# A change to a kernel

A Trainium2 kernel in raw Bass. Each change is traced through the code before it is run; then its result is given, and at the end why.

## The inputs

From the reference program:

~~~python
D_MODEL = 1024
BATCH = 1
SEQ = 1024
DEPTH = 2
DEC_BATCH = 1
DEC_SEQ = 32
PAST_LEN = 256
CHUNK = 64
N_AB_LAYERS = (DEPTH + 1) // 2
N_C_LAYERS = DEPTH // 2
A_WIDTH = D_MODEL // 2
B_WIDTH = D_MODEL // 2
B_GROUPS = 8
B_HEAD_DIM = B_WIDTH // B_GROUPS
GMLP_CHUNK = 128
CONV_A_WIDTH = 31
C_WIDTH = D_MODEL
CONV_C_WIDTH = 3
D_FF = 2816
CONV_F_WIDTH = 3
EPS = 1e-6
kernel_name = "hybrid_streaming_conv_gmlp_encoder_step"
_drawn_inputs = setup_inputs
def setup_inputs(seed: int = 0) -> dict:
    key = jax.random.key(seed)
    ks = jax.random.split(key, 24)
    nrm = jax.random.normal
    f32 = jnp.float32
    d = D_MODEL
    return {
        "x_prompt": nrm(ks[0], (BATCH, SEQ, d), f32),
        "x_sample": nrm(ks[1], (DEC_BATCH, DEC_SEQ, d), f32),
        "state_conv_a": 0.5 * nrm(ks[2], (N_AB_LAYERS, DEC_BATCH, CONV_A_WIDTH - 1, A_WIDTH), f32),
        "state_conv_c": nrm(ks[3], (N_C_LAYERS, DEC_BATCH, CONV_C_WIDTH - 1, C_WIDTH), f32),
        "state_ffn": nrm(ks[4], (DEPTH, DEC_BATCH, CONV_F_WIDTH - 1, D_FF), f32),
        "norm_mix": 1.0 + 0.05 * nrm(ks[5], (DEPTH, d), f32),
        "norm_ffn": 1.0 + 0.05 * nrm(ks[6], (DEPTH, d), f32),
        "norm_final": 1.0 + 0.05 * nrm(ks[7], (d,), f32),
        "w_in_ab": nrm(ks[8], (N_AB_LAYERS, d, 2 * A_WIDTH + 2 * B_WIDTH), f32) * d ** -0.5,
        "conv_a_w": nrm(ks[9], (N_AB_LAYERS, CONV_A_WIDTH, A_WIDTH), f32) * CONV_A_WIDTH ** -0.5,
        "conv_a_b": 0.02 * nrm(ks[10], (N_AB_LAYERS, A_WIDTH), f32),
        "ln_a_g": 1.0 + 0.05 * nrm(ks[11], (N_AB_LAYERS, A_WIDTH), f32),
        "ln_a_b": 0.02 * nrm(ks[12], (N_AB_LAYERS, A_WIDTH), f32),
        "ln_v_g": 1.0 + 0.05 * nrm(ks[13], (N_AB_LAYERS, B_WIDTH), f32),
        "ln_v_b": 0.02 * nrm(ks[14], (N_AB_LAYERS, B_WIDTH), f32),
        "ws_b": nrm(ks[15], (N_AB_LAYERS, B_GROUPS, GMLP_CHUNK, GMLP_CHUNK), f32) * GMLP_CHUNK ** -0.5,
        "bs_b": 1.0 + 0.05 * nrm(ks[16], (N_AB_LAYERS, B_GROUPS, GMLP_CHUNK), f32),
        "w_out_ab": nrm(ks[17], (N_AB_LAYERS, A_WIDTH + B_WIDTH, d), f32) * (A_WIDTH + B_WIDTH) ** -0.5,
        "w_in_c": nrm(ks[18], (N_C_LAYERS, d, 3 * C_WIDTH), f32) * d ** -0.5,
        "conv_c_w": nrm(ks[19], (N_C_LAYERS, CONV_C_WIDTH, C_WIDTH), f32) * CONV_C_WIDTH ** -0.5,
        "w_out_c": nrm(ks[20], (N_C_LAYERS, C_WIDTH, d), f32) * C_WIDTH ** -0.5,
        "w_up": nrm(ks[21], (DEPTH, d, 2 * D_FF), f32) * d ** -0.5,
        "conv_f_w": nrm(ks[22], (DEPTH, CONV_F_WIDTH, D_FF), f32) * CONV_F_WIDTH ** -0.5,
        "w_down": nrm(ks[23], (DEPTH, D_FF, d), f32) * D_FF ** -0.5,
    }
def setup_inputs(seed=0):
    import zlib
    import numpy as np
    out = dict(_drawn_inputs(seed))
    spreads = {}
    factors = {'conv_a_b': 2.819, 'ln_a_b': 5.895, 'ln_v_b': 3.01}
    for name, (base, spread) in spreads.items():
        noise = np.random.default_rng([zlib.crc32(name.encode()), seed]).standard_normal(out[name].shape)
        drawn = base * np.exp(spread * noise) if base else spread * noise
        out[name] = __import__('jax').numpy.asarray(drawn.astype(out[name].dtype))
    for name, factor in factors.items():
        out[name] = (out[name] * factor).astype(out[name].dtype)
    return out
~~~

## The kernel

This version passes the check below. Parts that the changes do not touch are left out, as marked.

~~~python
import numpy as np
import concourse.bass as bass
from concourse import mybir
from contextlib import ExitStack
F32 = mybir.dt.float32
F32R = mybir.dt.float32r
ALU = mybir.AluOpType
ACT = mybir.ActivationFunctionType
P = 128
D = 1024
SEQ = 1024
DEC = 32
DFF = 2816
AW = 512
TAPS_A = 31
EPS = 1e-6
KD = D // P
SAMPLE = SEQ
COLS = SEQ + DEC
# ... lines 20 to 22 left out
GAP = 2
GAP_COLS = COLS + GAP
ROW_TILES = 9
FF_TILES = DFF // P
FF_BLOCKS = FF_TILES // 2
# ... lines 28 to 44 left out
AB_SLABS = 24
# ... lines 46 to 51 left out
AB_JOBS = 40
# ... lines 53 to 60 left out
C_JOBS = C_UPS + 24
KP = KD // 2
HALF = COLS // 2
PART = HALF // 2
HALF_PROMPT = SEQ - HALF
X_B11, X_T1, X_B21, X_B22, X_T2, X_T3, X_T4 = (HALF * i for i in range(7))
X_B12 = X_T1
KP_COLS = 7 * HALF
GROUPS = 7
# ... lines 70 to 72 left out
UNITS = []
# ... lines 74 to 77 left out
FF_DONE = 2 * FF_BLOCKS * GROUPS + 8 * FF_BLOCKS
FF_EVAC = 2 * FF_BLOCKS * 4 + 8 * FF_BLOCKS
FIRST = ("pair", 0, 0)
# ... lines 81 to 86 left out
DONE0 = _starts(AB_JOBS, FF_DONE, C_JOBS)
# ... lines 88 to 98 left out
def group_done(p, b, q, i):
    return _unit_at(p, DONE0, GROUPS, 8, ("pair", b, q)) + i + 1
# ... lines 101 to 107 stand in the diff
    return _unit_at(p, EVAC0, 4, 8, ("pair", b, q)) + which
def down_read(p, b, m):
    return _unit_at(p, EVAC0, 4, 8, ("down", b)) + m + 1
def step_of(p, unit, i=0):
    return _unit_at(p, STEP0, GROUPS, 2, unit) + i - (0 if unit == FIRST else GROUPS - FIRST_ENTRIES)
def pos_of(p, unit, i=0):
    at = _unit_at(p, POS0, GROUPS, 4, unit) + (i if unit[0] == "pair" else 2 * i)
    return at - (0 if unit == FIRST else GROUPS - FIRST_POS)
def slab_of(p, unit, i=0):
    return _unit_at(p, SLAB0, 2, 2, unit) + i
def _tables():
    released, last_step = [], []
    after = []
# ... lines 121 to 132 left out
        for unit in UNITS:
# ... lines 134 to 146 left out
    at, after = DONE0[2], []
# ... lines 148 to 159 left out
LOADED = [16 * (1 + sum(raw_slot(i) == raw_slot(n) for i in range(n))) for n in range(N_SLABS)]
def evacuated(job):
    return job + 1 if job < JOB_V[0] else job - 7
def c_done(job):
# ... lines 164 to 173 stand in the diff
    with ExitStack() as ctx:
        place_at = [1152]
        def place(name, cols, dt=F32):
# ... lines 177 to 182 left out
        def sem(name):
            return ctx.enter_context(nc.semaphore(name))
        x, _ = place("x", KD * COLS)
        xs_hi, xs_hi_at = place("xs_hi", KP * KP_COLS, F32R)
        xs_lo, xs_lo_at = place("xs_lo", KP * KP_COLS, F32R)
# ... lines 188 to 193 left out
        r_rows, _ = place("r_rows", COLS)
        sumsq = r_rows
# ... lines 196 to 230 left out
        psum = ctx.enter_context(nc.psum_tensor("psum", [P, 8, 512], F32))
        def cst(name, at, n=1):
            at += OFF[name]
            return const[:, at:at + n] if at < AB_CONST else ab_const[:, at - AB_CONST:at - AB_CONST + n]
        x_t = x[:].rearrange("p (m n) -> p m n", m=KD)
# ... lines 236 to 245 left out
        GW = GAP_COLS + 2
        conv_in = [work[:, 0:GW], tail_hi[:, 0:GW]]
        conv_out = [work[:, GW:GW + GAP_COLS], tail_hi[:, GW:GW + GAP_COLS]]
        at = GW + GAP_COLS
        prod = [work[:, at:at + COLS], work[:, at + COLS:at + 2 * COLS]]
        factor = conv_in[0][:, 2:2 + COLS]
        c_factor = [prod[1], tail_hi[:, 2 * GW:2 * GW + COLS]]
        c_prod = [prod[0], tail_lo[:, 0:COLS]]
        slots_hi = overlay("slots_hi", act_hi_at, 0, 2 * COLS)
        slots_lo = overlay("slots_lo", act_lo_at, 0, 2 * COLS)
# ... lines 256 to 267 stand in the diff
        tmp = [work[:, i * COLS:(i + 1) * COLS] for i in range(2)]
        tap_prod = [raw[:, 2 * SLAB:2 * SLAB + AO_COLS], work[:, 2 * COLS:2 * COLS + AO_COLS]]
# ... lines 270 to 274 left out
        at = ROW_TILES * AW
# ... lines 276 to 284 left out
        def half(ap, i):
            return ap[:, i * HALF:(i + 1) * HALF]
        def xs(buf, kp, which, cols=HALF):
            at = kp * KP_COLS + which
            return buf[:, at:at + cols]
        def normed_tile(buf, m):
            return xs(buf, m // 2, X_B21 if m % 2 else X_B11, COLS)
        def ring(p, unit, i=0):
# ... lines 293 to 328 left out
        tile_done = sem("tile_done")
        tile_evacuated = sem("tile_evacuated")
        xg_hi_ready = sem("xg_hi_ready")
        xg_ready = sem("xg_ready")
        square_ready = sem("square_ready")
        squares_summed = sem("squares_summed")
# ... lines 335 to 337 left out
        r_spread = sem("r_spread")
# ... lines 339 to 355 left out
        early_sum = sem("early_sum")
# ... lines 357 to 377 left out
        silu_done = sem("silu_done")
# ... lines 379 to 384 stand in the diff
        t1_ready = sem("t1_ready")
        t2_ready = sem("t2_ready")
        t3_ready = sem("t3_ready")
        t4_ready = sem("t4_ready")
        part_copied = sem("part_copied")
# ... lines 390 to 392 left out
        stored = sem("stored")
        block = ctx.enter_context(nc.Block())
        @block.sync
        def _(sp):
            def load_slab(n):
                sp.dma_start(raw_at(n), slabs[n:n + 1, :, :].rearrange("s p n -> p (s n)")).then_inc(
                    raw_loaded[raw_slot(n)], 16)
            def load_slabs(first, end):
                for n in range(first, end):
                    before = n - 2 if n < AB_SLABS else n - 4
                    sp.wait_ge(weights_ready, LAST_STEP[before] + 1)
                    load_slab(n)
            def load_x(m):
                sp.dma_start(x_t[:, m, :], x_in[m * P:(m + 1) * P, :]).then_inc(x_loaded[m], 16)
            load_slab(0)
            gains = slice(OFF["gain"], OFF["gain"] + 5 * KD)
            sp.dma_start(const[:, gains], consts_in[:, gains]).then_inc(gains_loaded, 16)
# ... lines 410 to 413 left out
            sp.dma_start(ab_const, consts_in[:, AB_CONST:N_CONST]).then_inc(ab_const_loaded, 16)
            load_slabs(2, 4)
# ... lines 416 to 422 stand in the diff
            load_slabs(4, 14)
            sp.wait_ge(v_sample_ready, 2)
            sp.dma_start(v_out, lnv_g).then_inc(v_stored, 16)
            load_slabs(14, 18)
            sp.wait_ge(tile_evacuated, evacuated(JOB_S[3]))
            sp.wait_ge(v_stored, 16)
            sp.wait_ge(a_conv_done, 6)
# ... lines 430 to 462 left out
        def _(pe):
# ... lines 464 to 519 left out
            def phase_start(p):
                slab = SLAB0[p]
                early, late = (4, 6) if p == 0 else (0, 5)
                up_job(p, 0, slab, 0, fresh=True)
# ... lines 524 to 530 stand in the diff
                up_part(1, ring1, range(late, KD)).then_inc(tile_done, 1)
            def turn_v(c):
# ... lines 533 to 646 left out
            def first_pair(p):
                s = p // 2
                n = 2 * FF_BLOCKS * s
                def weights(i):
                    pe.wait_ge(weights_ready, step_of(p, FIRST, i) + 1)
# ... lines 652 to 655 left out
                def gate_tile(kps, first_bank, x_even, x_odd):
                    for kp in kps:
# ... lines 658 to 660 left out
                        last = block_product(a12, x_odd, first_bank, kp, False, kp == KP - 1)
                    last.then_inc(tile_done, 1)
                gate_tile(range(KP - 1), x_bank, X_B11, X_B21)
                pe.wait_ge(tile_evacuated, EVAC0[p])
# ... lines 665 to 671 stand in the diff
                    last = block_product(a21, X_B11, Z_BANK, kp, kp == 0, False)
                last.then_inc(tile_done, 1)
                pe.wait_ge(part_copied, 3 * n + 1)
                for kp in range(KP):
                    last = block_product(a21, X_B12, x_bank, kp, kp == 0, False)
                last.then_inc(tile_done, 1)
# ... lines 678 to 683 stand in the diff
                last.then_inc(tile_done, 1)
            def pair(p, b, q):
# ... lines 686 to 690 left out
                def weights(i):
                    pe.wait_ge(weights_ready, step_of(p, unit, i) + 1)
                    return ring(p, unit, i)
                def combined(ready):
                    if second:
                        pe.wait_ge(ready, KP * (s + 1))
# ... lines 697 to 774 left out
            for m in range(KD):
# ... lines 776 to 787 left out
                    last = down_tile(m % 2, slab, m % 2 * 4 + k, k, k, 4)
# ... lines 789 to 795 stand in the diff
                                            one[:], start=True, stop=True)
# ... lines 797 to 830 left out
        def _(pool):
# ... lines 832 to 838 left out
            def split_lo(step, slab, src):
                pool.wait_ge(weights_hi, step + 1)
                nc.gpsimd.tensor_tensor(w_lo[:, slab], src, w_hi[:, slab].bitcast(F32),
                                        ALU.subtract).then_inc(weights_ready, 1)
            def split_lo_halves(step, slab, src):
# ... lines 844 to 846 left out
                nc.gpsimd.tensor_tensor(w_lo[:, b], src[:, ENTRY:SLAB], w_hi[:, b].bitcast(F32),
                                        ALU.subtract).then_inc(weights_ready, 1)
            def lo(p, n):
                split_lo(LAST_STEP[n], plain_ring(p, n), raw_at(n))
            def entry_lo(p, b, q, *entries):
                for i in entries:
                    split_lo(step_of(p, ("pair", b, q), i), ring(p, ("pair", b, q), i), entry(p, b, q, i))
# ... lines 854 to 860 stand in the diff
                pool.wait_ge(mean_sq_ready, p + 1)
                nc.gpsimd.tensor_tensor(r_col[:, 0:ROW_TILES], mean_sq[:, 0:ROW_TILES], minus_half[:, 0:ROW_TILES],
                                        ALU.pow).then_inc(r_col_ready, 1)
            def pool_taps(c, first, end):
                for i in range(first, end):
# ... lines 866 to 875 left out
                    nc.gpsimd.tensor_tensor(pool_sum[c % 2], a, tap_prod[(POOL_TAPS * c + i) % 2],
                                            ALU.add).then_inc(a_pool_sum, 1)
            def row_rstd(n):
# ... lines 879 to 905 stand in the diff
                    else:
                        for i in range(2):
                            split_lo_halves(step_of(p, unit, i), ring(p, unit, i), raw_at(slab_of(p, unit, i)))
            lo(0, 0)
            lo(0, 1)
# ... lines 911 to 930 left out
            n0 = SLAB0[2]
# ... lines 932 to 963 left out
        def _(act):
# ... lines 965 to 976 left out
            def entry_hi(p, b, q, *entries):
                unit = ("pair", b, q)
                sums = 4 * ((2 * FF_BLOCKS - 1) * (p // 2) + 2 * b + q - 1)
                for i in entries:
                    act.wait_ge(tile_done, RELEASED[pos_of(p, unit, i) - RING])
                    if i in (0, 5) or unit == FIRST:
                        n = slab_of(p, unit, 1 if i == 0 or i == 1 else 0)
                        act.wait_ge(raw_loaded[raw_slot(n)], LOADED[n])
                    elif i > 1:
                        act.wait_ge(sums_ready, sums + (3, 2, 1, 0, 4)[i - 2])
                    nc.scalar.activation(w_hi[:, ring(p, unit, i)], entry(p, b, q, i),
                                         ACT.Copy).then_inc(weights_hi, 1)
            def hi(n):
                split_hi(0, n)
            def xg_high(p, m):
                nc.scalar.activation(hi_t[:, m, :], x_t[:, m, :], ACT.Identity,
                                     scale=cst("gain", p * KD + m)).then_inc(xg_hi_ready, 1)
# ... lines 994 to 997 left out
            def tap_products(c, first, end):
                for i in range(first, end):
# ... lines 1000 to 1007 left out
                    nc.scalar.activation(tap_prod[(POOL_TAPS * c + i) % 2], a_in[c][:, k:k + AO_COLS], ACT.Identity,
                                         scale=cst("conv_a_w", c * TAPS_A + k)).then_inc(a_tap_product, 1)
# ... lines 1010 to 1063 left out
            def v_norm():
                act.wait_ge(neg_mean_ready, 1)
                for t in reversed(range(ROW_TILES)):
                    n = P if t < 8 else DEC
                    nc.scalar.activation(v_rows[0:n, t, :], v_rows[0:n, t, :], ACT.Identity,
                                         scale=rstd[0:n, t:t + 1],
# ... lines 1070 to 1104 left out
            def a_silu(c):
                act.wait_ge(a_normed, c + 1)
                nc.scalar.activation(a_out[c], a_out[c], ACT.Silu, scale=cst("ln_a_g", c),
                                     bias=cst("ln_a_b", c)).then_inc(a_silu_done, 1)
            a_silu(0)
            a_silu(1)
            for c in range(4):
# ... lines 1112 to 1119 left out
                nc.scalar.activation(ah[c][:, SAMPLE:SAMPLE + DEC], a_out[c][:, AO_SAMPLE:AO_SAMPLE + DEC],
                                     ACT.Copy).then_inc(act_hi_ready, 1)
            def last_down(p, n0, read):
                for m in range(KD):
                    if m in (0, 2, 4):
                        split_hi(p - 1, n0 + 1 + m // 2)
# ... lines 1126 to 1159 stand in the diff
                nc.scalar.activation(g[:, at + PART:2 + SEQ], psum[:, Y_BANK + 1, 0:split],
# ... lines 1161 to 1177 stand in the diff
                    nc.scalar.activation(xs(xs_hi, kp, X_T1), t1[kp], ACT.Copy).then_inc(t1_hi, 1)
            def hidden_hi(p, b, q):
                a = ACT0[p] + 2 * b + q
                act.wait_ge(product_done, a - ACT0[1] + 1)
                if b == FF_BLOCKS - 1:
                    act.wait_ge(tile_done, group_done(p, b, 1, GROUPS - 1))
                elif b >= 1:
                    act.wait_ge(tile_done, down_done(p, b - 1, KD - 1))
                slot = q + (2 if b == FF_BLOCKS - 1 else 0)
                nc.scalar.activation(ah[slot], prod[q], ACT.Copy).then_inc(act_hi_ready, 1)
            def silu_gate(p, b, q):
                l = p // 2
# ... lines 1190 to 1197 stand in the diff
            def pair(p, at):
                unit, before, after = UNITS[at], UNITS[at - 1], UNITS[at + 1]
# ... lines 1200 to 1204 left out
                if before == FIRST:
                    entry_hi(p, b, q, 2)
                    t1_high(p)
                    entry_hi(p, b, q, 3)
                else:
                    entry_hi(p, b, q, *((2, 3) if before[0] == "down" else (3,)))
                act.wait_ge(tile_done, group_done(p, b, q, 0))
# ... lines 1212 to 1219 stand in the diff
                if q == 0 and b >= 2:
                    hidden_hi(p, b - 1, 1)
                if before[0] == "pair":
                    silu_gate(p, before[1], before[2])
                entry_hi(p, b, q, 5)
                act.wait_ge(tile_done, group_done(p, b, q, 2))
# ... lines 1226 to 1232 stand in the diff
                    hidden_hi(p, 0, 1)
                if after[0] == "pair":
                    entry_hi(p, after[1], after[2], 0, 1, 2)
                else:
                    down_hi(p, after[1], 0)
            def down(p, at):
                unit, before = UNITS[at], UNITS[at - 1]
# ... lines 1240 to 1246 left out
                after = UNITS[at + 1]
# ... lines 1248 to 1259 left out
            n0 = SLAB0[2]
# ... lines 1261 to 1281 left out
            for c in range(3):
                cols = chunk(c)
                for m in range(KD):
                    act.wait_ge(tile_evacuated, FINAL_EVAC + KD * c + m + 1)
                    nc.scalar.activation(end_square[m][:, cols], x_t[:, m, cols],
                                         ACT.Square).then_inc(square_ready, 1)
                    if m >= DVE_Y:
                        act.wait_ge(square_ready, KD * (4 + c) + m + 1)
                        nc.scalar.activation(x_t[:, m, cols], x_t[:, m, cols], ACT.Identity,
                                             scale=cst("gain", 4 * KD + m)).then_inc(x_scaled, 1)
        @block.vector
        def _(dve):
# ... lines 1294 to 1299 left out
            def times_r(done, pset, out):
                dve.wait_ge(tile_done, done)
                dve.tensor_tensor(wide(out), wide_banks(pset), wide(r_rows), ALU.mult)
# ... lines 1303 to 1319 stand in the diff
                dve.scalar_tensor_tensor(lo_t[:, m, :], x_t[:, m, :], cst("gain", p * KD + m),
                                         hi_t[:, m, :].bitcast(F32), ALU.mult,
                                         ALU.subtract).then_inc(xg_ready, 1)
            def add_down(done, before, pset, m, loaded=None):
# ... lines 1324 to 1326 left out
                dve.wait_ge(tile_evacuated, before)
                dve.tensor_tensor(wide(x_t[:, m, :]), wide_banks(pset), wide(x_t[:, m, :]), ALU.add)
                dve.tensor_tensor(x_t[:, m, chunk(2)], rest_bank(pset), x_t[:, m, chunk(2)],
                                  ALU.add).then_inc(tile_evacuated, 1)
# ... lines 1331 to 1359 left out
            def conv_more(t, par, w_at, w_name, k):
                dve.wait_ge(conv_tap, t * 3 + k)
                dve.scalar_tensor_tensor(conv_out[par], conv_in[par][:, k:k + GAP_COLS], cst(w_name, w_at + k),
                                         conv_out[par], ALU.mult, ALU.add).then_inc(conv_tap, 1)
            def low(out, src, high):
                return dve.tensor_tensor(out, src, high.bitcast(F32), ALU.subtract)
# ... lines 1366 to 1368 left out
            for m in range(KD):
# ... lines 1370 to 1376 stand in the diff
            rms(0)
            def ab_times_r(job, out):
                times_r(job + 1, job % 2, out)
            def tap(c, k):
                if k < DVE_TAPS:
                    w = cst("conv_a_w", c * TAPS_A + k)
                    src = a_in[c][:, k:k + SEQ]
                if k == 0:
# ... lines 1385 to 1388 left out
                    dve.tensor_scalar(conv_acc, src, w, b, ALU.mult, ALU.add).then_inc(a_tap, 1)
                elif k < DVE_TAPS:
                    dve.wait_ge(a_tap, DVE_TAPS * c + k)
                    dve.scalar_tensor_tensor(conv_acc, src, w, conv_acc, ALU.mult, ALU.add).then_inc(a_tap, 1)
                else:
# ... lines 1394 to 1399 left out
                    part = pool_sum[c % 2]
# ... lines 1401 to 1548 left out
            def sums(p, b, q, which, s1_free=None):
                unit = ("pair", b, q)
                u, g = slab_of(p, unit, 0), slab_of(p, unit, 1)
                n = 4 * ((2 * FF_BLOCKS - 1) * (p // 2) + 2 * b + q - 1)
                a11, a12, a21, a22 = raw_half(g, 0), raw_half(g, 1), raw_half(u, 0), raw_half(u, 1)
                if which == 1:
                    dve.wait_ge(raw_loaded[raw_slot(u)], LOADED[u])
                    dve.wait_ge(raw_loaded[raw_slot(g)], LOADED[g])
                    if s1_free is not None:
                        dve.wait_ge(weights_ready, s1_free + 1)
                    dve.tensor_tensor(s1, a21, a22, ALU.add).then_inc(sums_ready, 1)
                    dve.tensor_tensor(a21, a21, a11, ALU.subtract).then_inc(sums_ready, 1)
                elif which == 2:
                    dve.wait_ge(weights_ready, step_of(p, unit, 0) + 1)
                    dve.wait_ge(sums_ready, n + 2)
                    dve.tensor_tensor(a11, s1, a11, ALU.subtract).then_inc(sums_ready, 1)
                else:
                    dve.wait_ge(weights_ready, step_of(p, unit, 1) + 1)
                    dve.wait_ge(sums_ready, n + 3)
                    dve.tensor_tensor(a12, a12, a11, ALU.subtract).then_inc(sums_ready, 1)
            def normed_low(p, m):
                dve.wait_ge(xg_hi_ready, KD * p + m + 1)
                dve.scalar_tensor_tensor(normed_tile(xs_lo, m), x_t[:, m, :], cst("gain", p * KD + m),
                                         normed_tile(xs_hi, m).bitcast(F32), ALU.mult,
                                         ALU.subtract).then_inc(xg_ready, 1)
            def last_down(p, add):
                for m in range(KD):
# ... lines 1576 to 1602 stand in the diff
                    low(xs(xs_lo, kp, X_T1), t1[kp], xs(xs_hi, kp, X_T1)).then_inc(t1_ready, 1)
            def clear_history(*buffers):
                for g in buffers:
                    dve.memset(g[:, 0:2], 0.0)
            def hidden_lo(p, b, q):
# ... lines 1608 to 1610 left out
                low(al[slot], prod[q], ah[slot]).then_inc(act_ready, 1)
            def pair_number(p, b, q):
                return 2 * FF_BLOCKS * (p // 2) + 2 * b + q
# ... lines 1614 to 1642 stand in the diff
                conv_tap_k(p, 0, 0, 2)
            def gate_second_half(p, b, q):
# ... lines 1645 to 1647 left out
                at = 2 + HALF
# ... lines 1649 to 1652 left out
                dve.tensor_tensor(g[:, 2 + SAMPLE + GAP:2 + GAP_COLS], psum[:, x_bank + 1, split:PART],
                                  r_rows[:, SAMPLE:COLS], ALU.mult).then_inc(tile_evacuated, 1)
# ... lines 1655 to 1668 left out
            def pair(p, at):
                unit, before, after = UNITS[at], UNITS[at - 1], UNITS[at + 1]
# ... lines 1671 to 1682 left out
                def c11():
                    dve.wait_ge(tile_done, group_done(p, b, q, 1))
                    dve.wait_ge(product_done, ACT0[p] - ACT0[1] + 2 * b + q)
                    dve.wait_ge(part_copied, 3 * n + 1)
                    p1 = first_p1 if before == FIRST else half(prod[q], 1)
                    dve.tensor_tensor(two(g0), halves_of(Y_BANK), two(p1), ALU.add).then_inc(tile_evacuated, 1)
                    dve.wait_ge(tile_evacuated, pair_read(p, b, q, C11_READ))
                    dve.tensor_tensor(g0, g0, r_rows[:, 0:HALF], ALU.mult).then_inc(gate_scaled, 1)
                def c22():
                    dve.wait_ge(tile_done, group_done(p, b, q, 4))
                    dve.wait_ge(part_copied, 3 * n + 3)
                    dve.tensor_tensor(two(half(prod[q], 1)), halves_of(x_bank), two(half(prod[q], 1)),
                                      ALU.add).then_inc(tile_evacuated, 1)
                def c21():
                    dve.wait_ge(tile_done, group_done(p, b, q, 5))
# ... lines 1698 to 1705 stand in the diff
                    sums(p, after[1], after[2], 2)
                else:
                    if leads:
                        sums(p, after[1], after[2], 1, step_of(p, unit, 4))
                    if follows:
                        product(p, before[1], before[2])
# ... lines 1712 to 1719 left out
                dve.tensor_tensor(prod[q], prod[q], r_rows[:], ALU.mult).then_inc(up_scaled, 1)
# ... lines 1721 to 1724 left out
            def down(p, at):
                unit, before, after = UNITS[at], UNITS[at - 1], UNITS[at + 1]
# ... lines 1727 to 1828 left out
                    dve.scalar_tensor_tensor(x_t[:, m, cols], x_t[:, m, cols], cst("gain", 4 * KD + m),
                                             r_rows[:, cols], ALU.mult, ALU.mult).then_inc(y_ready, 1)
# ... lines 1831 to 1854 left out
def _pack(inputs):
# ... lines 1856 to 1865 left out
    def down(w, row, n_k, s):
        n_m = 8 // n_k
        part = w[row:row + n_k * P, s * n_m * P:(s + 1) * n_m * P]
# ... lines 1869 to 1879 left out
        for unit in UNITS:
# ... lines 1881 to 1887 left out
    for half in range(2):
# ... lines 1889 to 1898 left out
    parts = {
# ... lines 1900 to 1943 left out
~~~

## The check

Each version is built for the chip and then run in the instruction-level simulator with its race detector on. The run must end, and the outputs must be finite and agree with the reference within bounds. A version can fail by a data race, a semaphore race, a deadlock, NaN or inf, wrong values, a read of memory that it has not written, or a refusal by the build. The simulator fills memory that was never written with NaN and refuses most reads of bytes that still belong to an earlier tile.

## Change 1, to the kernel above

~~~diff
--- before.py
+++ after.py
@@ -101,7 +101,7 @@
 def down_done(p, b, m):
     return _unit_at(p, DONE0, GROUPS, 8, ("down", b)) + m + 1
 C11_READ, C22_READ, C21_READ, C12_READ = 1, 2, 3, 4
-FIRST_UP_READ = 2
+FIRST_UP_READ = 3
 def pair_read(p, b, q, which):
     if (b, q) == (0, 1):
         which = {C22_READ: 1, C21_READ: 2, C11_READ: 3, C12_READ: 4}[which]
@@ -164,10 +164,8 @@
     return DONE0[2] + job + 1
 def c_read(job):
     return EVAC0[2] + job + 1
-EARLY = [3, 6, 3, 6, 3, 3, 3]
-LATE = [KD - 1 - n for n in EARLY]
-EARLY0 = [sum(EARLY[:k]) for k in range(8)]
-LATE0 = [sum(LATE[:k]) for k in range(8)]
+POOL_SUMS = 3
+DVE_SUMS = KD - POOL_SUMS - 1
 ACT0 = [0, 8, 8 + FF_TILES, 8 + FF_TILES + KD]
 CONV0 = [None, 0, FF_TILES, FF_TILES + KD]
 def build(nc, x_in, slabs, consts_in, mix_in, bs_in, lnv_in, y_out, a_state, c_state, f_state, v_out):
@@ -256,12 +254,11 @@
         def quarter(buf, i):
             return buf[:, i * HALF:(i + 1) * HALF]
         t1 = [quarter(slots_hi, kp) for kp in range(KP)]
-        t2 = [quarter(slots_lo, 0), prod[1][:, 0:HALF]] * 2
-        t3 = [quarter(slots_lo, 1), prod[1][:, HALF:COLS]] * 2
-        t4 = [quarter(slots_lo, 2), conv_out[0][:, 0:HALF], quarter(slots_lo, 2), quarter(slots_lo, 2)]
-        b11 = [quarter(slots_lo, 3), conv_out[0][:, HALF:COLS]] * 2
+        b11 = [quarter(slots_lo, kp) for kp in range(KP)]
         first_p1 = quarter(slots_lo, 2)
         first_factor = slots_lo[:, 0:COLS]
+        b22, t3 = conv_out[0][:, 0:HALF], conv_out[0][:, HALF:COLS]
+        t2, t4 = prod[1][:, 0:HALF], prod[1][:, HALF:COLS]
         t_sq = [sumsq[:]] + [conv_in[0][:, 0:COLS], prod[0]] * 4
         a_in = [(tail_hi, tail_lo)[c // 2][:, c % 2 * A_COLS:(c % 2 + 1) * A_COLS] for c in range(4)]
         a_out = [a[:, 0:AO_COLS] for a in a_in]
@@ -379,6 +376,8 @@
         y_ready = sem("y_ready")
         sums_ready = sem("sums_ready")
         b11_made = sem("b11_made")
+        b22_made = sem("b22_made")
+        t1_made = sem("t1_made")
         t_made = sem("t_made")
         t_hi = sem("t_hi")
         t1_hi = sem("t1_hi")
@@ -416,7 +415,7 @@
             others = slice(5 * KD, AB_CONST)
             sp.dma_start(const[:, others], consts_in[:, others]).then_inc(const_loaded, 16)
             sp.wait_ge(xg_ready, KD)
-            sp.wait_ge(squares_summed, LATE0[1])
+            sp.wait_ge(squares_summed, DVE_SUMS)
             sp.dma_start(mix_w, mix_in.rearrange("p (g i) -> p g i", g=8)).then_inc(mix_loaded, 16)
             sp.dma_start(mix_b, bs_in.rearrange("p (c i) -> p c i", c=4)).then_inc(mix_loaded, 16)
             sp.dma_start(lnv, lnv_in).then_inc(mix_loaded, 16)
@@ -524,7 +523,7 @@
                 (banks_free if p == 0 else c_banks_free)(1)
                 ring1 = slab_ready(p, slab + 1)
                 up_part(1, ring1, range(0, early))
-                pe.wait_ge(squares_summed, LATE0[p + 1])
+                pe.wait_ge(squares_summed, DVE_SUMS * (p + 1))
                 rms_stats(p, psum[:, 0, CH + 2:CH + 2 + ROW_TILES])
                 up_part(1, ring1, range(early, late))
                 rms_spread(p, psum[:, 0, CH + 30:CH + 30 + ROW_REST])
@@ -665,7 +664,7 @@
                 gate_tile(range(KP - 1), Y_BANK, X_B12, X_B22)
                 gate_tile([KP - 1], x_bank, X_B11, X_B21)
                 gate_tile([KP - 1], Y_BANK, X_B12, X_B22)
-                pe.wait_ge(squares_summed, LATE0[p + 1])
+                pe.wait_ge(squares_summed, DVE_SUMS * (p + 1))
                 rms_stats(p, psum[:, 7, 0:ROW_TILES])
                 a21 = weights(2)
                 for kp in range(KP):
@@ -678,6 +677,7 @@
                 a22 = weights(3)
                 for kp in range(KP):
                     block_product(a22, X_B21, Z_BANK, kp, False, kp == KP - 1)
+                pe.wait_ge(part_copied, 3 * n + 3)
                 rms_spread(p, psum[:, Y_BANK, 300:300 + ROW_REST])
                 for kp in range(KP):
                     last = block_product(a22, X_B22, x_bank, kp, False, kp == KP - 1)
@@ -789,7 +789,7 @@
                 last.then_inc(tile_done, 1)
             ffn(3)
             def chunk_stats(c):
-                pe.wait_ge(squares_summed, LATE0[5 + c])
+                pe.wait_ge(squares_summed, DVE_SUMS * (5 + c))
                 for t, (at, rows) in enumerate(FINAL_ROWS[c]):
                     n = 4 * c + t
                     last = nc.tensor.matmul(psum[0:rows, 7, n:n + 1], sumsq[:, at:at + rows],
@@ -854,7 +854,7 @@
             def early_squares(k, p, m, parts=square, cols=slice(0, COLS)):
                 pool.wait_ge(square_ready, KD * p + m + 1)
                 if m > 1:
-                    pool.wait_ge(early_sum, EARLY0[k] + m - 1)
+                    pool.wait_ge(early_sum, POOL_SUMS * k + m - 1)
                 nc.gpsimd.tensor_tensor(sumsq[:, cols], (parts[0] if m == 1 else sumsq)[:, cols],
                                         parts[m][:, cols], ALU.add).then_inc(early_sum, 1)
             def r_of_frames(p):
@@ -879,27 +879,28 @@
                 pool.wait_ge(var_ready, n)
                 nc.gpsimd.tensor_tensor(rstd, var_eps, minus_half[:, 0:ROW_TILES], ALU.pow).then_inc(rstd_ready, 1)
             def last_down(p, n0):
-                for kp in range(3):
-                    lo(p - 1, n0 + 1 + kp)
-                    early_squares(p, p, 2 * kp + 1, t_sq)
-                    early_squares(p, p, 2 * kp + 2, t_sq)
+                s = p // 2
+                lo(p - 1, n0 + 1)
+                early_squares(p, p, 1, t_sq)
+                lo(p - 1, n0 + 2)
+                early_squares(p, p, 2, t_sq)
+                t4_lo(s, 0)
+                early_squares(p, p, 3, t_sq)
+                lo(p - 1, n0 + 3)
+                t4_lo(s, 1)
+                entry_lo(p, 0, 0, 0, 1)
+                if p == 1:
+                    pool.wait_ge(stored, 16)
+                t4_lo(s, 2)
+                entry_lo(p, 0, 0, 2, 3)
+                t4_lo(s, 3)
             def t4_lo(s, kp):
                 pool.wait_ge(t_hi, 3 * (KP * s + kp) + 3)
-                nc.gpsimd.tensor_tensor(xs(xs_lo, kp, X_T4), t4[kp], xs(xs_hi, kp, X_T4).bitcast(F32),
+                nc.gpsimd.tensor_tensor(xs(xs_lo, kp, X_T4), t4, xs(xs_hi, kp, X_T4).bitcast(F32),
                                         ALU.subtract).then_inc(t4_ready, 1)
             def ffn(p):
-                s = p // 2
-                entry_lo(p, 0, 0, 0, 1, 2, 3)
-                if p == 1:
-                    pool.wait_ge(stored, 16)
-                t4_lo(s, 0)
-                t4_lo(s, 1)
                 r_of_frames(p)
-                entry_lo(p, 0, 1, 0)
-                t4_lo(s, 2)
-                entry_lo(p, 0, 1, 1)
-                t4_lo(s, 3)
-                entry_lo(p, 0, 1, *range(2, GROUPS))
+                entry_lo(p, 0, 1, *range(GROUPS))
                 for unit in UNITS[2:]:
                     if unit[0] == "pair":
                         entry_lo(p, unit[1], unit[2], *range(GROUPS))
@@ -1126,34 +1127,40 @@
                     act.wait_ge(tile_evacuated, read(m))
                     nc.scalar.activation(normed_tile(xs_hi, m), x_t[:, m, :], ACT.Identity,
                                          scale=cst("gain", p * KD + m)).then_inc(xg_hi_ready, 1)
-                    if m > 2:
-                        act.wait_ge(early_sum, EARLY0[p] + m - 2)
+                    if m > 5:
+                        act.wait_ge(squares_summed, DVE_SUMS * p + m - 5)
+                    elif m > 2:
+                        act.wait_ge(early_sum, POOL_SUMS * p + m - 2)
                     nc.scalar.activation(t_sq[m], x_t[:, m, :], ACT.Square).then_inc(square_ready, 1)
+                    if m % 2:
+                        make_b22(p, m // 2)
+                    elif m:
+                        t_high(p, m // 2 - 1)
                     if m == 5:
                         entry_hi(p, 0, 0, 0, 1)
                 entry_hi(p, 0, 0, 2, 3)
-            def make_b11(p, kp):
-                s = p // 2
-                if kp == 0:
-                    act.wait_ge(tile_done, DONE0[p])
-                elif kp > 1:
-                    act.wait_ge(t_made, 4 * (KP * s + kp - 2) + 1)
-                nc.scalar.activation(b11[kp], half(x_t[:, 2 * kp, :], 0), ACT.Identity,
-                                     scale=cst("gain", p * KD + 2 * kp)).then_inc(b11_made, 1)
+            def make_b22(p, kp):
+                if kp:
+                    act.wait_ge(t_made, 3 * (KP * (p // 2) + kp) - 2)
+                nc.scalar.activation(b22, half(x_t[:, 2 * kp + 1, :], 1), ACT.Identity,
+                                     scale=cst("gain", p * KD + 2 * kp + 1)).then_inc(b22_made, 1)
+            def make_b11(p):
+                act.wait_ge(tile_done, DONE0[p])
+                for kp in range(KP):
+                    nc.scalar.activation(b11[kp], half(x_t[:, 2 * kp, :], 0), ACT.Identity,
+                                         scale=cst("gain", p * KD + 2 * kp)).then_inc(b11_made, 1)
             def t_high(p, kp):
-                made = 4 * (KP * (p // 2) + kp)
-                for i, (at, t) in enumerate(((X_T2, t2), (X_T3, t3), (X_T4, t4))):
-                    act.wait_ge(t_made, made + 2 + i)
-                    nc.scalar.activation(xs(xs_hi, kp, at), t[kp], ACT.Copy).then_inc(t_hi, 1)
+                made = 3 * (KP * (p // 2) + kp)
+                for i, (at, t) in enumerate(((X_T3, t3), (X_T2, t2), (X_T4, t4))):
+                    act.wait_ge(t_made, made + 1 + i)
+                    nc.scalar.activation(xs(xs_hi, kp, at), t, ACT.Copy).then_inc(t_hi, 1)
             def first_pair(p):
                 g = conv_in[0]
                 split = HALF_PROMPT - PART
-                make_b11(p, 0)
-                make_b11(p, 1)
-                t_high(p, 0)
-                make_b11(p, 2)
+                make_b11(p)
+                t_high(p, KP - 1)
                 act.wait_ge(tile_done, group_done(p, 0, 0, GATE_DONE))
-                act.wait_ge(squares_summed, LATE0[p + 1])
+                act.wait_ge(squares_summed, DVE_SUMS * (p + 1))
                 nc.scalar.activation(two(g[:, 2:2 + HALF]), halves_of(X_BANKS[0]), ACT.Copy).then_inc(part_copied, 1)
                 at = 2 + HALF
                 nc.scalar.activation(g[:, at:at + PART], psum[:, Y_BANK, 0:PART], ACT.Copy)
@@ -1161,17 +1168,12 @@
                                      ACT.Copy).then_inc(part_copied, 1)
                 nc.scalar.activation(g[:, 2 + SAMPLE + GAP:2 + GAP_COLS], psum[:, Y_BANK + 1, split:PART],
                                      ACT.Copy).then_inc(part_copied, 1)
-                entry_hi(p, 0, 1, 0)
-                t_high(p, 1)
-                make_b11(p, 3)
-                t_high(p, 2)
-                entry_hi(p, 0, 1, 1)
+                entry_hi(p, 0, 1, 0, 1)
                 act.wait_ge(r_spread, p + 1)
                 nc.scalar.activation(r_rows[:, 0:1024], psum[:, 6:8, :].rearrange("p a b -> p (a b)"),
                                      ACT.Copy).then_inc(r_ready, 1)
                 nc.scalar.activation(r_rows[:, 1024:COLS], psum[:, Y_BANK, 300:300 + ROW_REST],
                                      ACT.Copy).then_inc(r_ready, 1)
-                t_high(p, 3)
             def t1_high(p):
                 act.wait_ge(tile_done, group_done(p, 0, 0, FIRST_DONE))
                 for kp in range(KP):
@@ -1190,8 +1192,6 @@
                 t = CONV0[p] + 2 * b + q
                 f = factor if (b, q) != (0, 0) else first_factor
                 act.wait_ge(conv_tap, t * 3 + 3)
-                if (b, q) == (0, 0):
-                    act.wait_ge(t2_ready, KP * (l + 1))
                 nc.scalar.activation(f[:, 0:SEQ], conv_out[0][:, 0:SEQ], ACT.Silu)
                 nc.scalar.activation(f[:, SAMPLE:COLS], conv_out[0][:, SAMPLE + GAP:GAP_COLS],
                                      ACT.Silu).then_inc(silu_done, 1)
@@ -1212,8 +1212,7 @@
                 if b >= 1:
                     act.wait_ge(act_ready, ACT0[p] + 2 * (b - 1) + q + 1)
                 else:
-                    act.wait_ge(t3_ready, KP * (s + 1))
-                    act.wait_ge(t4_ready, KP * (s + 1))
+                    act.wait_ge(t1_made, KP * (s + 1))
                 p1 = first_p1 if before == FIRST else half(prod[q], 1)
                 nc.scalar.activation(two(p1), halves_of(x_bank), ACT.Copy).then_inc(part_copied, 1)
                 entry_hi(p, b, q, 4)
@@ -1226,7 +1225,9 @@
                 nc.scalar.activation(two(half(prod[q], 0)), halves_of(x_bank), ACT.Copy).then_inc(part_copied, 1)
                 entry_hi(p, b, q, 6)
                 act.wait_ge(tile_done, group_done(p, b, q, 3))
-                if before != FIRST:
+                if before == FIRST:
+                    act.wait_ge(t4_ready, KP * (s + 1))
+                else:
                     act.wait_ge(tile_evacuated, pair_read(p, b, q, C11_READ))
                 nc.scalar.activation(two(half(prod[q], 1)), halves_of(Z_BANK), ACT.Copy).then_inc(part_copied, 1)
                 if q == 0 and b == 1:
@@ -1303,17 +1304,15 @@
                 dve.tensor_tensor(out[:, chunk(2)], rest_bank(pset), r_rows[:, chunk(2)],
                                   ALU.mult).then_inc(tile_evacuated, 1)
             def late_squares(k, p, m, parts=square, cols=slice(0, COLS)):
-                n, first = LATE0[k], EARLY[k] + 1
+                n = DVE_SUMS * k
                 dve.wait_ge(square_ready, KD * p + m + 1)
-                part = parts[first][:, cols]
-                if m > first:
-                    if m > first + 1:
-                        dve.wait_ge(squares_summed, n + m - first - 1)
-                    dve.tensor_tensor(part, part, parts[m][:, cols], ALU.add).then_inc(squares_summed, 1)
+                if m > 5:
+                    dve.wait_ge(squares_summed, n + m - 5)
+                part = parts[4][:, cols]
+                dve.tensor_tensor(part, part, parts[m][:, cols], ALU.add).then_inc(squares_summed, 1)
                 if m == KD - 1:
-                    if m > first:
-                        dve.wait_ge(squares_summed, n + m - first)
-                    dve.wait_ge(early_sum, EARLY0[k + 1])
+                    dve.wait_ge(squares_summed, n + 3)
+                    dve.wait_ge(early_sum, POOL_SUMS * (k + 1))
                     dve.tensor_tensor(sumsq[:, cols], sumsq[:, cols], part, ALU.add).then_inc(squares_summed, 1)
             def xg_low(p, m):
                 dve.wait_ge(xg_hi_ready, KD * p + m + 1)
@@ -1370,7 +1369,7 @@
                 xg_low(0, m)
             for m in range(5, KD):
                 late_squares(0, 0, m)
-            dve.wait_ge(squares_summed, LATE0[1])
+            dve.wait_ge(squares_summed, DVE_SUMS)
             for c in range(4):
                 dve.memset(a_in[c][:, 0:HA], 0.0).then_inc(glu_written, 1)
             dve.wait_ge(pad_cleared, 1)
@@ -1576,27 +1575,48 @@
                     add(m)
                     if m >= 1:
                         normed_low(p, m - 1)
-                    if m >= 6:
-                        late_squares(p, p, m - 1, t_sq)
+                    if m in (2, 4, 6):
+                        combine(p, m // 2 - 1)
+                    if m in (3, 5):
+                        combined_low(p, m // 2 - 1)
+                    if m >= 5:
+                        square_sum(p, m - 1)
                 normed_low(p, KD - 1)
+                square_sum(p, KD - 1)
+                combined_low(p, 2)
+            def square_sum(p, m):
+                dve.wait_ge(square_ready, KD * p + m + 1)
+                if m == POOL_SUMS + 1:
+                    dve.wait_ge(early_sum, POOL_SUMS * (p + 1))
+                else:
+                    dve.wait_ge(squares_summed, DVE_SUMS * p + m - POOL_SUMS - 1)
+                dve.tensor_tensor(sumsq[:], sumsq[:], t_sq[m], ALU.add).then_inc(squares_summed, 1)
             def combine(p, kp):
-                s = p // 2
-                made, hi_at = 4 * (KP * s + kp), 3 * (KP * s + kp)
+                n = KP * (p // 2) + kp
                 x_e, x_o = x_t[:, 2 * kp, :], x_t[:, 2 * kp + 1, :]
                 g_e, g_o = cst("gain", p * KD + 2 * kp), cst("gain", p * KD + 2 * kp + 1)
-                dve.wait_ge(b11_made, KP * s + kp + 1)
-                dve.scalar_tensor_tensor(t1[kp], half(x_e, 1), g_e, b11[kp], ALU.mult, ALU.subtract).then_inc(t_made, 1)
-                dve.wait_ge(t_made, made + 1)
-                dve.scalar_tensor_tensor(t2[kp], half(x_o, 1), g_o, t1[kp], ALU.mult, ALU.subtract).then_inc(t_made, 1)
-                dve.wait_ge(t_made, made + 2)
-                dve.scalar_tensor_tensor(t3[kp], half(x_e, 0), g_e, t2[kp], ALU.mult, ALU.subtract).then_inc(t_made, 1)
-                if kp >= 2:
-                    dve.wait_ge(t4_ready, KP * s + (1, 3)[kp - 2])
-                dve.scalar_tensor_tensor(t4[kp], half(x_o, 0), g_o, t2[kp], ALU.mult, ALU.subtract).then_inc(t_made, 1)
-                dve.wait_ge(t_hi, hi_at + 1)
-                low(xs(xs_lo, kp, X_T2), t2[kp], xs(xs_hi, kp, X_T2)).then_inc(t2_ready, 1)
-                dve.wait_ge(t_hi, hi_at + 2)
-                low(xs(xs_lo, kp, X_T3), t3[kp], xs(xs_hi, kp, X_T3)).then_inc(t3_ready, 1)
+                dve.wait_ge(b22_made, n + 1)
+                if kp:
+                    dve.wait_ge(t3_ready, n)
+                    dve.wait_ge(t2_ready, n)
+                dve.scalar_tensor_tensor(t3, half(x_e, 1), g_e, b22, ALU.mult, ALU.subtract).then_inc(t_made, 1)
+                dve.wait_ge(t_made, 3 * n + 1)
+                dve.scalar_tensor_tensor(t2, half(x_e, 0), g_e, t3, ALU.mult, ALU.subtract).then_inc(t_made, 1)
+                dve.wait_ge(t_made, 3 * n + 2)
+                if kp:
+                    dve.wait_ge(t4_ready, n)
+                dve.scalar_tensor_tensor(t4, half(x_o, 0), g_o, t2, ALU.mult, ALU.subtract).then_inc(t_made, 1)
+            def combined_low(p, kp):
+                n = KP * (p // 2) + kp
+                dve.wait_ge(t_hi, 3 * n + 1)
+                low(xs(xs_lo, kp, X_T3), t3, xs(xs_hi, kp, X_T3)).then_inc(t3_ready, 1)
+                dve.wait_ge(t_hi, 3 * n + 2)
+                low(xs(xs_lo, kp, X_T2), t2, xs(xs_hi, kp, X_T2)).then_inc(t2_ready, 1)
+            def make_t1(p):
+                for kp in range(KP):
+                    dve.wait_ge(b11_made, KP * (p // 2) + kp + 1)
+                    dve.scalar_tensor_tensor(t1[kp], half(x_t[:, 2 * kp, :], 1), cst("gain", p * KD + 2 * kp), b11[kp],
+                                             ALU.mult, ALU.subtract).then_inc(t1_made, 1)
             def t1_low(p):
                 for kp in range(KP):
                     dve.wait_ge(t1_hi, KP * (p // 2) + kp + 1)
@@ -1614,29 +1634,27 @@
             def first_pair(p):
                 n = pair_number(p, 0, 0)
                 g = conv_in[0]
-                late_squares(p, p, KD - 1, t_sq)
-                dve.wait_ge(squares_summed, LATE0[p + 1])
+                dve.wait_ge(squares_summed, DVE_SUMS * (p + 1))
                 clear_history(g)
-                combine(p, 0)
-                combine(p, 1)
+                combine(p, KP - 1)
+                sums(p, 0, 1, 1)
+                combined_low(p, KP - 1)
+                make_t1(p)
                 mean_square(p, psum[:, 7, 0:ROW_TILES])
-                sums(p, 0, 1, 1)
-                combine(p, 2)
                 sums(p, 0, 1, 2)
-                combine(p, 3)
+                sums(p, 0, 1, 3)
                 dve.wait_ge(r_ready, 2 * (p + 1))
+                dve.wait_ge(part_copied, 3 * n + 3)
+                dve.tensor_tensor(g[:, 2:2 + SEQ], g[:, 2:2 + SEQ], r_rows[:, 0:SEQ], ALU.mult).then_inc(tile_evacuated, 1)
+                sample = g[:, 2 + SAMPLE + GAP:2 + GAP_COLS]
+                dve.tensor_tensor(sample, sample, r_rows[:, SAMPLE:COLS], ALU.mult).then_inc(tile_evacuated, 1)
                 dve.wait_ge(tile_done, group_done(p, 0, 0, FIRST_DONE))
                 for i, bank in enumerate((Z_BANK, X_BANKS[0])):
                     dve.tensor_tensor(two(half(prod[0], i)), halves_of(bank), two(half(r_rows[:], i)),
                                       ALU.mult).then_inc(tile_evacuated, 1)
-                sums(p, 0, 1, 3)
                 t1_low(p)
-                dve.wait_ge(part_copied, 3 * n + 3)
-                dve.tensor_tensor(g[:, 2:2 + SEQ], g[:, 2:2 + SEQ], r_rows[:, 0:SEQ], ALU.mult).then_inc(tile_evacuated, 1)
-                sample = g[:, 2 + SAMPLE + GAP:2 + GAP_COLS]
-                dve.tensor_tensor(sample, sample, r_rows[:, SAMPLE:COLS], ALU.mult).then_inc(tile_evacuated, 1)
                 dve.wait_ge(tile_evacuated, pair_read(p, 0, 0, C12_READ))
-                dve.wait_ge(t4_ready, KP * (p // 2) + 2)
+                dve.wait_ge(t3_ready, KP * (p // 2 + 1))
                 at_f = p // 2 * FF_TILES
                 conv_start(CONV0[p], 0, at_f * 3, "conv_f_w", at_f * 2, "state_f", new_f, at_f * 4)
                 conv_tap_k(p, 0, 0, 1)
@@ -1698,8 +1716,8 @@
                     dve.tensor_tensor(two(half(prod[q], 0)), halves_of(Z_BANK), two(half(prod[q], 0)),
                                       ALU.add).then_inc(tile_evacuated, 1)
                 if before == FIRST:
+                    sums(p, after[1], after[2], 1, step_of(p, unit, 4))
                     c22()
-                    sums(p, after[1], after[2], 1, step_of(p, unit, 4))
                     c21()
                     product(p, 0, 0)
                     c11()
~~~

### Trace

1. Hunks in order.
   - `FIRST_UP_READ` goes 2→3. `EARLY`/`LATE` become `POOL_SUMS = 3`, `DVE_SUMS = 4`.
   - Buffers: `b11` becomes four quarters of `slots_lo`. `b22`, `t3` become halves of `conv_out[0]`, and `t2`, `t4` halves of `prod[1]`. `b22_made` and `t1_made` are new.
   - SP and PE: `squares_summed` waits become multiples of `DVE_SUMS`, and PE gains `part_copied, 3 * n + 3` before `rms_spread`.
   - Pool: `last_down` interleaves `t4_lo`, and `stored` moves between `t4_lo(s, 1)` and `t4_lo(s, 2)`.
   - ACT: `make_b22` and `t_high` enter `last_down`. `make_b11` is one loop. Waits change in `silu_gate` and `pair`.
   - DVE: `late_squares`, `square_sum`, `combine`, `combined_low`, `make_t1`, the order in `first_pair`, and `sums` ahead of `c22`.

2. Counts. `late_squares` makes sums at m=5, 6, 7 plus the closing one, so 4 per k. `square_sum` runs m=4..7, also 4. Pool makes m=1, 2, 3, so 3 per k. PE waits 4(p+1), matching. For k=0 the printed loop is `range(5, KD)`. An unseen loop starting at 4 would now add `parts[4]` to itself; those callers are left out, and nothing printed shows one.

3. `t_sq` reuse. Odd m is `conv_in[0]`, even m from 2 on is `prod[0]`. ACT at m=3, 4, 5 waits `early_sum` 3p+1, +2, +3, which are sums 1, 2, 3. At m=6 it waits `squares_summed` 4p+1, which is `square_sum(4)`; at m=7, 4p+2, which is `square_sum(5)`. Each is the previous reader of that buffer. `square_sum(4)` waits for all Pool sums before touching `sumsq`, and 5, 6, 7 wait 4p+1, 2, 3.

4. Algebra. Call the four parts e0, e1, o0, o1. Formerly t1=e1−e0, t2=o1−t1, t3=e0−t2=e1−o1, t4=o0−t2. Now t3=e1−b22=e1−o1, t2=e0−t3=e0−e1+o1, t4=o0−t2. These agree, and `t_high` pairs made+1 with T3, +2 with T2, +3 with T4.

5. Single-buffer reuse, s=0.
   - kp=1: `make_b22` waits `t_made` 3·1−2=1, when t3 of kp=0 has read b22.
   - `combine(p, 1)` waits `t3_ready` 1 and `t2_ready` 1. Those lows waited `t_hi` 1 and 2, so ACT's reads are over too.
   - t4 waits `t4_ready` 1, from Pool after `t_hi` 3.
   - kp=3 waits `t_made` 7, then t3/t2/t4 ready 3. The same chain holds.

6. Can `last_down` cycle?
   - DVE m=2 adds tile 2, then `combine(0)` needs `b22_made` 1 from ACT m=1.
   - ACT m=2 then passes `t_high(0)`. Pool does `t4_lo(0)` after sum 2, then sum 3.
   - DVE m=4 `combine(1)` needs b22 of ACT m=3 and that `t4_lo(0)`.
   - Pool's `lo(n0+3)` needs only ACT's split at the start of m=4, and `t4_lo(1)` needs `t_high(1)` at its end.
   - DVE m=6 `combine(2)` needs `t4_ready` 2 and `b22_made` 3.
   - ACT m=6 needs `square_sum(4)`, issued in DVE's m=5. ACT m=7 needs `square_sum(5)`, issued in DVE's m=6 after `combine(2)`.
   - No wait points forward.

7. The tail. `combine(3)` needs `t4_lo(2)`, which sits behind `entry_lo` 0, 1 and `stored`. The entries were made high in ACT's m=5. `t_high(3)` needs `combine(3)`, and `t4_lo(3)` follows it. `r_of_frames` waits `mean_square`, which DVE reaches after `make_t1`; that needs only `b11_made`, and ACT makes b11 once `tile_done` reaches `DONE0[p]`. `sums` 2 and 3 wait entries 0 and 1 of (0,1), which Pool splits after `r_of_frames`, and ACT makes them before its `r_spread` wait. PE's new `part_copied` wait is met by ACT copies that need `GATE_DONE`, already issued. No cycle.

8. Does `t1_high` read t1 before it is written? Its printed wait is only `FIRST_DONE`. Earlier on its queue, however, ACT waits `r_spread`. The printed links are `mean_square` behind `make_t1` on DVE, then Pool's `mean_sq_ready` wait and `r_col_ready`. PE's wait inside `rms_spread` is left out, but the spread is of that r. The Trainium skill's PSUM page calls these queues strict FIFO, so t1 is written first.

9. Buffers handed on. `first_p1` is `b11[2]`; ACT waits `t1_made`, after b11's last read. `first_factor` covers `b11[0..1]`, written after `conv_tap`, which DVE issues after `make_t1`. ACT's group-2 copy writes `prod[1]` half 0, which is t2. It has no t2 wait, but `t1_made` comes after `combined_low(p, KP - 1)` on DVE. The half-1 copy waits `t4_ready`. `conv_start` writes b22/t3 after `t3_ready` 4(s+1).

10. Are `conv_out[0]` and `prod[1]` free during `last_down`? `tmp[1]` (1056..2112) and `tap_prod[1]` (2112 onward) overlap them in `work`. The first write comes after `tile_evacuated` for tile 1, a full contraction over finished activations, so earlier elementwise users are past. In p=3, the C phase's `prod[1]` and `conv_out[0]` are consumed for the same reason.

11. `stored`. Old Pool waited before every T4; now kp 0 and 1 go first, at `xs_lo` 3168 and 6864. kp 2 is at 10560. If the tail overlay begins past `KD * COLS` = 8448, the first two lie outside it. A further point: the old low T2/T3 of kp 2 (9504..10560) followed `t4_ready`, hence `stored`; now `combined_low(p, 2)` needs only `t4_ready` 2, ahead of it. The source of that DMA is left out, so no overlap is shown. Old ACT wrote T2 high of kp 2 with no printed link to `stored`, which fits a source lying elsewhere but does not prove it.

12. `FIRST_UP_READ`. The old increments were Z 1, X 2, gate 3, 4. Now gate is 1, 2, Z is 3, X is 4. A value of 3 covers `Z_BANK` only. Does the user need `X_BANKS[0]`? The r spread in banks 6–7 is live while X0, Y and Z hold first-pair results, which suggests the other X pair is 6–7 and is what pair (0,1) uses. Z is then the only bank needing this wait, and 3 suffices. The use itself is left out.

13. `sums` ahead of `c22` waits for entry 4 of (0,1). ACT makes that entry after the group-0 copy and Pool splits it. Neither needs `c22`, so no hold-up is seen. `rms_spread` now follows the Y copies, which keeps ACT off `Y_BANK` while PE writes it.

14. Weighing. Semaphore totals, reuse chains and algebra close. What remains open is the place of `stored`'s source and the bank behind `FIRST_UP_READ`; either would surface as a data race. The riskiest new access is `t1_high`'s read of t1, closed by `act.wait_ge(r_spread, p + 1)`. The forecast is a pass, with a race the main alternative.

Verdict before the run: it passes the check (chance of passing: 72 in 100).

### Result

The version passed the check. It also gave the right result on a Trainium2 chip.

## Why change 1 passed

A near version failed with a data race:

~~~text
PsumBankConflict: PSUM bank conflict (core 0): PE WRITE(psum) and the earlier Activation READ(psum) both use PSUM bank 2, partitions 0-31, and nothing orders them: the earlier instruction is Activation instruction #256 and engine PE is only synchronized with Activation instructions through #255.
Prior Instruction I-18072 : ACT Activation out=[dt.float32@work_58_set+530:[[4230, 128], [1, 264]]] in=[dt.float32@psum_set+1024:[[4096, 128], [1, 264]], 0, 1, 0] func=ActivationFunctionType.Copy 
[cut]
~~~

From that version to this one:

~~~diff
--- before.py
+++ after.py
@@ -678,4 +678,5 @@
                 for kp in range(KP):
                     block_product(a22, X_B21, Z_BANK, kp, False, kp == KP - 1)
+                pe.wait_ge(part_copied, 3 * n + 3)
                 rms_spread(p, psum[:, Y_BANK, 300:300 + ROW_REST])
                 for kp in range(KP):
~~~

The easiest break was Y_BANK. ACT copies the first pair's gate out of it with `psum[:, Y_BANK, 0:PART]`, and PE then writes `rms_spread(p, psum[:, Y_BANK, 300:300 + ROW_REST])` into other columns of the same bank. The added `pe.wait_ge(part_copied, 3 * n + 3)` orders them.

The near version lacks only that line. Its message names an ACT read at psum+1024, which is bank 2, 264 wide, into work+530. That fits `g[:, at:at + PART]` with `at = 2 + HALF` = 530. This copy has no increment. PE knew ACT only through #255, likely the `part_copied` 3n+1 copy that PE had awaited. The PE instruction is not named in the printed part; the differing line makes it likely the spread.

Before the change, `mean_square` came after `combine(p, 1)`, whose `t_hi` waits needed `t_high(p, 1)`, issued on ACT after the copies. If the spread waits for r, which left-out lines must show, that ordered it. Now `mean_square` needs only ACT work issued before the copies, so that link is gone.

The deciding rule is the message's: same bank, same partitions, no order. The Trainium skill's PSUM page agrees that disjoint columns of one bank still collide. The near version on a chip: not run.

The trace in hindsight. Step 13 decided it: "`rms_spread` now follows the Y copies", which is the wait the near version lacks. It did not say that moving `mean_square` ahead of the copies made the wait necessary, and step 14 ranked `t1_high`'s read of t1 as riskiest instead. Step 7 looked at the new wait only for a deadlock.

Step 8 leaned on the left-out body of `rms_spread`, step 11 on the unseen source of `stored`, and step 12 on a guess about the banks behind `FIRST_UP_READ`. The simulator found no race in the last two, and the chip's result was right. Neither shows where that source lies or which banks are used.

To carry over. When a change moves work across engines so that a statistic is ready earlier, check whether a PSUM write fed by it was ordered after another engine's reads of that bank only through the old chain, even where the columns are disjoint.
